# A change to a kernel

A Trainium2 kernel in Tile. Each change is traced through the code before it is run; then its result is given, and at the end why.

## The inputs

From the reference program:

~~~python
D_MODEL = 2048
BATCH = 1
SEQ = 256
DEPTH = 2
HEAD_DIM = 128
N_HEADS_A = 8
N_HEADS_B = 8
Q_BLOCK = 128
MOBA_BLOCK = 256
MOBA_TOPK = 3
MOBA_Q_CHUNK = 64
N_BUCKETS = 32
MAX_DISTANCE = 128
MLA_HEADS = 16
MLA_Q_RANK = 512
MLA_KV_RANK = 512
MLA_NOPE = 128
MLA_ROPE = 64
MLA_V = 128
ROPE_THETA = 10000.0
D_FF = -(-8 * D_MODEL // (3 * 256)) * 256
DEEPNORM_ALPHA = (2 * DEPTH) ** 0.25
DEEPNORM_BETA = (8 * DEPTH) ** -0.25
N_EVEN = (DEPTH + 1) // 2
N_ODD = DEPTH // 2
DA = N_HEADS_A * HEAD_DIM
DB = N_HEADS_B * HEAD_DIM
AB_SPLITS = (DA, 2 * DA, 3 * DA, 3 * DA + N_HEADS_A,
             3 * DA + N_HEADS_A + DB, 3 * DA + N_HEADS_A + 2 * DB)
AB_IN = 3 * DA + N_HEADS_A + 3 * DB
AB_OUT = DA + DB
MLA_IN = MLA_Q_RANK + MLA_KV_RANK + MLA_ROPE
kernel_name = "fox_moba_mla_deepnorm_hybrid"
_drawn_inputs = setup_inputs
def setup_inputs(seed: int = 0) -> dict:
    key = jax.random.key(seed)
    ks = jax.random.split(key, 16)
    f32 = jnp.float32
    def w(k, shape, fan_in, gain=1.0):
        return jax.random.normal(k, shape, f32) * (gain * fan_in ** -0.5)
    x = jax.random.normal(ks[0], (BATCH, SEQ, D_MODEL), f32)
    ab_w_in = w(ks[1], (N_EVEN, D_MODEL, AB_IN), D_MODEL)
    ab_forget_bias = 3.0 + 0.1 * jax.random.normal(ks[2], (N_EVEN, N_HEADS_A), f32)
    ab_w_out = w(ks[3], (N_EVEN, AB_OUT, D_MODEL), AB_OUT, DEEPNORM_BETA)
    rel_bias = 0.2 * jax.random.normal(ks[4], (N_BUCKETS, N_HEADS_B), f32)
    mla_w_in = w(ks[5], (N_ODD, D_MODEL, MLA_IN), D_MODEL)
    mla_q_norm = 1.0 + 0.02 * jax.random.normal(ks[6], (N_ODD, MLA_Q_RANK), f32)
    mla_kv_norm = 1.0 + 0.02 * jax.random.normal(ks[7], (N_ODD, MLA_KV_RANK), f32)
    mla_w_uq = w(ks[8], (N_ODD, MLA_Q_RANK, MLA_HEADS * (MLA_NOPE + MLA_ROPE)), MLA_Q_RANK)
    mla_w_ukv = w(ks[9], (N_ODD, MLA_KV_RANK, MLA_HEADS * (MLA_NOPE + MLA_V)), MLA_KV_RANK)
    mla_w_out = w(ks[10], (N_ODD, MLA_HEADS * MLA_V, D_MODEL), MLA_HEADS * MLA_V, DEEPNORM_BETA)
    ffn_w_gate = w(ks[11], (DEPTH, D_MODEL, D_FF), D_MODEL)
    ffn_w_up = w(ks[12], (DEPTH, D_MODEL, D_FF), D_MODEL)
    ffn_w_down = w(ks[13], (DEPTH, D_FF, D_MODEL), D_FF, DEEPNORM_BETA)
    ln_g = 1.0 + 0.02 * jax.random.normal(ks[14], (DEPTH, 2, D_MODEL), f32)
    ln_b = 0.02 * jax.random.normal(ks[15], (DEPTH, 2, D_MODEL), f32)
    return {"x": x, "ab_w_in": ab_w_in, "ab_forget_bias": ab_forget_bias,
            "ab_w_out": ab_w_out, "rel_bias": rel_bias, "mla_w_in": mla_w_in,
            "mla_q_norm": mla_q_norm, "mla_kv_norm": mla_kv_norm, "mla_w_uq": mla_w_uq,
            "mla_w_ukv": mla_w_ukv, "mla_w_out": mla_w_out, "ffn_w_gate": ffn_w_gate,
            "ffn_w_up": ffn_w_up, "ffn_w_down": ffn_w_down, "ln_g": ln_g, "ln_b": ln_b}
def setup_inputs(seed=0):
    import zlib
    import numpy as np
    out = dict(_drawn_inputs(seed))
    spreads = {}
    factors = {'ab_forget_bias': 64.0, 'rel_bias': 6.364, 'mla_q_norm': 8.0, 'mla_kv_norm': 8.0}
    for name, (base, spread) in spreads.items():
        noise = np.random.default_rng([zlib.crc32(name.encode()), seed]).standard_normal(out[name].shape)
        drawn = base * np.exp(spread * noise) if base else spread * noise
        out[name] = __import__('jax').numpy.asarray(drawn.astype(out[name].dtype))
    for name, factor in factors.items():
        out[name] = (out[name] * factor).astype(out[name].dtype)
    return out
~~~

## The kernel

This version passes the check below. Parts that the changes do not touch are left out, as marked.

~~~python
import math
from contextlib import ExitStack
import concourse.bass as bass
import concourse.tile as tile
from concourse import mybir
from concourse.masks import make_identity
from concourse._compat import with_exitstack
F32 = mybir.dt.float32
F32R = mybir.dt.float32r
AF = mybir.ActivationFunctionType
ALU = mybir.AluOpType
P = 128
S = 256
D = 2048
DFF = 5632
ALPHA = 4 ** 0.25
BIG = 1.0e30
HPMAX = 1040
NRAW = 5
NW = 9
LEAD = 5
GAPS = (2, 2, 2)
QA, KA, VA, FA, QB, KB, VB = 0, 1024, 2048, 3072, 3080, 4104, 5128
C_R1, C_UU, C_MA, C_COS, C_SIN, C_OH, C_N = 0, 256, 512, 768, 896, 1024, 1280
class Chunk:
    def __init__(self, name, xs, kslots, subs, src, tags=("mm",)):
        self.name = name
        self.xs = xs
        self.kslots = kslots
        self.subs = subs
        self.src = src
        self.tags = tags
        self.nh = len(kslots) // 2
        self.n = sum(n for n, _ in subs) if subs else 0
        self.ps = {}
        self.done = None
@with_exitstack
def trunk_kernel(ctx: ExitStack, tc: tile.TileContext, x, ab_w_in, b_f, ab_w_out,
# ... lines 39 to 41 left out
    PSUM = bass.MemoryType.PSUM
    const = ctx.enter_context(tc.tile_pool(name="const", bufs=1))
    feed = ctx.enter_context(tc.tile_pool(name="feed", bufs=1))
    psum = ctx.enter_context(tc.tile_pool(name="psum", bufs=1, space=PSUM))
    dram = ctx.enter_context(tc.tile_pool(name="dram", bufs=1, space=bass.MemoryType.DRAM))
    ctx.enter_context(tc.manual_schedule())
    XH = const.tile([P, 16, S], F32R, name="XH")
    XL = const.tile([P, 16, S], F32R, name="XL")
    YH = const.tile([P, 16, S], F32R, name="YH")
    YL = const.tile([P, 16, S], F32R, name="YL")
    ident = const.tile([P, P], F32, name="ident")
    R1 = const.tile([P, 256], F32R, name="R1")
    UU = const.tile([P, 256], F32, name="UU")
    MA = const.tile([P, 256], F32, name="MA")
    COS = const.tile([P, 2, 64], F32, name="COS")
    SIN = const.tile([P, 2, 64], F32, name="SIN")
    LFH = const.tile([P, 2, 8], F32R, name="LFH")
    LFL = const.tile([P, 2, 8], F32, name="LFL")
    neghalf = const.tile([P, 1], F32, name="neghalf")
    xs_d = dram.tile([S, D], F32, name="xs_d")
    t_d = dram.tile([8, P, 384], F32, name="t_d")
    make_identity(nc, ident)
    nc.gpsimd.memset(neghalf, -0.5)
    cnt = [0]
    def uid(s):
        cnt[0] += 1
        return f"{s}{cnt[0]}"
    def ptile(tag):
        return psum.tile([P, 512], F32, name=uid(tag), tag=tag,
                         bufs={"mm": 4, "att": 2, "tp": 2}[tag])
    def hilo(hi, lo, src):
        nc.scalar.activation(hi, src, AF.Copy)
        nc.vector.tensor_tensor(lo, src, hi.bitcast(F32), op=ALU.subtract)
    def mm3(o, lh, ll, rh, rl, start, stop):
        nc.tensor.matmul(o, lh, rh, start=start, stop=False)
        nc.tensor.matmul(o, lh, rl, start=False, stop=False)
        nc.tensor.matmul(o, ll, rh, start=False, stop=stop)
    visits = []
    chunks = {}
    def add_chunk(name, xs, kslots, srcs, tags=None):
        subs = []
        o = 0
        for n in srcs[0]:
            subs.append((n, o))
            o += n
        c = Chunk(name, xs, kslots, subs, srcs[1], tags or ("mm",) * len(subs))
        c.n = o
        chunks[name] = c
        return c
    def kmajor(c, hs=None):
        for h in (range(c.nh) if hs is None else hs):
            visits.append((c, h, (0, 1)))
    def lead_end(c):
        kmajor(c, range(c.nh - LEAD))
        for t in (0, 1):
            for h in range(c.nh - LEAD, c.nh):
                visits.append((c, h, (t,)))
    def lead_begin(c):
        for t in (0, 1):
            for h in range(LEAD):
                visits.append((c, h, (t,)))
        kmajor(c, range(LEAD, c.nh))
    def rows(w, k0, cols):
        return [(o, n, w[k0:k0 + 256, c0:c0 + n].rearrange("(k p) c -> p k c", p=P))
                for o, n, c0 in cols]
    K16 = list(range(16))
    w0 = ab_w_in[0]
    for g in range(4):
        q0, k0, v0 = ((QA, KA, VA) if g < 2 else (QB, KB, VB))
        h4 = (g % 2) * 4
        if g == 0:
            c = add_chunk("v0", "X", K16, ([260, 260], lambda h: rows(
                w0, h * 256, [(0, 512, VA), (512, 8, FA)])), ("mm", "att"))
        else:
            c = add_chunk(f"v{g}", "X", K16, ([512], lambda h, a=v0 + h4 * P: rows(
                w0, h * 256, [(0, 512, a)])))
        kmajor(c)
        for u in range(2):
# ... lines 120 to 122 left out
            kmajor(c)
    def w_out_part(pre, w):
        cs = [add_chunk(f"{pre}{c}", "Y", K16, ([512], lambda h, c=c: rows(
            w, h * 256, [(0, 512, c * 512)]))) for c in range(4)]
# ... lines 127 to 132 left out
    GROUPS = ((0, 1, 2), (3, 4, 5, 6), (7, 8, 9, 10))
# ... lines 134 to 177 left out
    for i, (c, h, toks) in enumerate(visits):
        if (c.name, h) not in pid:
            pid[c.name, h] = len(pieces)
            pieces.append((c, h))
        last_use[c.name, h] = i
    raws, wts = {}, {}
    def feed_dma(j):
        if j >= len(pieces):
            return
        c, h = pieces[j]
        r = feed.tile([P, HPMAX], F32, name=uid("raw"), tag="raw", bufs=NRAW)
        v = r[:, :2 * c.n].rearrange("p (k c) -> p k c", k=2)
        for o, n, src in c.src(h):
            nc.sync.dma_start(v[:, :, o:o + n], src)
        raws[j] = r
    use_pool = set()
    def feed_split(j):
        if j >= len(pieces):
            return
        c, h = pieces[j]
        r = raws.pop(j)
        wh = feed.tile([P, HPMAX], F32R, name=uid("wh"), tag="wh", bufs=NW)
        wl = feed.tile([P, HPMAX], F32R, name=uid("wl"), tag="wl", bufs=NW)
        n = 2 * c.n
        nc.scalar.activation(wh[:, :n], r[:, :n], AF.Copy)
        eng = nc.gpsimd if j in use_pool else nc.vector
        eng.tensor_tensor(wl[:, :n], r[:, :n], wh[:, :n].bitcast(F32), op=ALU.subtract)
        wts[j] = (wh[:, :n].rearrange("p (k c) -> p k c", k=2),
                  wl[:, :n].rearrange("p (k c) -> p k c", k=2))
    fs = {}
    def feed_more(lim):
        while fs["nsp"] < min(lim, len(pieces)):
            feed_split(fs["nsp"])
            fs["nsp"] += 1
            while fs["nd"] < len(pieces) and fs["nd"] - fs["nsp"] < NRAW:
                feed_dma(fs["nd"])
                fs["nd"] += 1
    def emit_visit(i):
        c, h, toks = visits[i]
        j = pid[c.name, h]
        wh, wl = wts[j]
        ah, al = (XH, XL) if c.xs == "X" else (YH, YL)
        for t in toks:
            if t not in c.ps:
                c.ps[t] = [ptile(tag) for tag in c.tags]
        for kk in range(2):
            slot = c.kslots[2 * h + kk]
            for t in toks:
                ts_ = slice(t * P, (t + 1) * P)
                for si, (n, o) in enumerate(c.subs):
                    mm3(c.ps[t][si][:, :n], ah[:, slot, ts_], al[:, slot, ts_],
                        wh[:, kk, o:o + n], wl[:, kk, o:o + n],
                        start=(h == 0 and kk == 0), stop=(h == c.nh - 1 and kk == 1))
    chains = []
    early, late = [], []
    def flush(fns):
        todo, fns[:] = list(fns), []
        for fn in todo:
            fn()
    head_state = {}
    def run_chains(i, cap, depth):
        left = dict(cap)
        for ch in list(chains):
            if i < ch["ready"]:
                continue
            prev = head_state.get(ch["head"] - depth, 99)
            if prev < ch["stage"] + 2:
                continue
            fn, res, gap = ch["fns"][ch["stage"]]
            if left[res] == 0:
                continue
            left[res] -= 1
            fn()
            ch["stage"] += 1
            ch["ready"] = i + gap
            last = ch["stage"] == len(ch["fns"])
            head_state[ch["head"]] = 99 if last else ch["stage"]
            if last:
                chains.remove(ch)
    def add_chain(head, fns, ready):
        chains.append({"head": head, "fns": fns, "stage": 0, "ready": ready})
        head_state[head] = 0
    after = {}
    def at(key, fn):
        after.setdefault(key, []).append(fn)
    hold = {}
    pools = {}
    def open_pool(nm):
        es = ExitStack()
        pools[nm] = (es, es.enter_context(tc.tile_pool(name=uid(nm), bufs=1)))
        return pools[nm][1]
    def close_pool(nm):
        pools.pop(nm)[0].close()
    def transposes(srcs):
        tp = ptile("tp")
        for i, s_ in enumerate(srcs):
            nc.tensor.transpose(tp[:, i * P:(i + 1) * P], s_, ident)
        return tp
    def softmax_stage(pool, bufs, head, sp, mask_t, st):
        pt = pool.tile([P, 384], F32, name=uid("P"), tag="P", bufs=bufs)
        sm = pool.tile([P, 8], F32, name=uid("sm"), tag="sm", bufs=bufs)
        for q, (a, b) in enumerate(((0, 128), (128, 384))):
            m = mask_t[:, 128:256] if q == 0 else mask_t
            nc.vector.tensor_tensor_reduce(
                out=pt[:, a:b], in0=sp[:, a:b], in1=m, scale=1.0, scalar=-3.0e38,
                op0=ALU.add, op1=ALU.max, accum_out=sm[:, q:q + 1])
        nc.vector.tensor_scalar(sm[:, 2:4], sm[:, 0:2], -1.0, None, op0=ALU.mult)
        def norm():
            nc.vector.reciprocal(sm[:, 6:8], sm[:, 4:6])
            for q, (a, b) in enumerate(((0, 128), (128, 384))):
                nc.vector.tensor_scalar(pt[:, a:b], pt[:, a:b], sm[:, 6 + q:7 + q], None,
                                        op0=ALU.mult)
        def exps():
            for q, (a, b) in enumerate(((0, 128), (128, 384))):
                nc.scalar.activation(pt[:, a:b], pt[:, a:b], AF.Exp, bias=sm[:, 2 + q:3 + q],
                                     accum_out=sm[:, 4 + q:5 + q])
            early.append(norm)
        late.append(exps)
        st["P"] = pt
    def make_head(pool, bufs, slot, srcs, mask_fn, vget, extra=None, pre=None):
        st = {}
        def s0():
            tp = transposes(srcs())
            qh = pool.tile([P, 512], F32R, name=uid("qkh"), tag="qkh", bufs=bufs)
            ql = pool.tile([P, 512], F32R, name=uid("qkl"), tag="qkl", bufs=bufs)
            hilo(qh, ql, tp)
            st["qk"] = (qh, ql)
            if pre is not None:
                pre(st)
        def s1():
            qh, ql = st["qk"]
            sp = ptile("att")
            for q, (a, b) in enumerate(((0, 128), (128, 384))):
                n = b - a
                qs = slice(q * P, (q + 1) * P)
                mm3(sp[:, a:b], qh[:, qs], ql[:, qs], qh[:, 256:256 + n], ql[:, 256:256 + n],
                    True, extra is None)
                if extra is not None:
                    extra(st, sp, q, a, b)
            softmax_stage(pool, bufs, slot, sp, mask_fn(), st)
        def s2():
            pt = st["P"]
            tp = transposes([pt[:, i * P:(i + 1) * P] for i in range(3)])
            ph = pool.tile([P, 384], F32R, name=uid("ph"), tag="ph", bufs=bufs)
            pl = pool.tile([P, 384], F32R, name=uid("pl"), tag="pl", bufs=bufs)
            hilo(ph, pl, tp[:, :384])
            st["PT"] = (ph, pl)
        def s3():
            ph, pl = st["PT"]
            yp = ptile("att")
            v0h, v0l = vget(0)
            v1h, v1l = vget(1)
            mm3(yp[:, 0:256], v0h, v0l, ph[:, 0:256], pl[:, 0:256], True, False)
            mm3(yp[:, 128:256], v1h, v1l, ph[:, 256:384], pl[:, 256:384], False, True)
            hilo(YH[:, slot, :], YL[:, slot, :], yp[:, :256])
        return [(s0, "tp", GAPS[0]), (s1, "att", GAPS[1]), (s2, "tp", GAPS[2]),
                (s3, "att", 1)]
    apool = open_pool("ab")
    T = {}
    vt = {}
    ZL = apool.tile([P, 2, 8], F32, name="ZL")
    BF = apool.tile([P, 8], F32, name="BF")
    def load_consts():
        ctile = feed.tile([P, HPMAX], F32, name="ctile", tag="raw", bufs=NRAW)
        oh = apool.tile([P, 256], F32, name="oh", tag="T", bufs=2)[:32, :]
        rb = apool.tile([32, 8], F32, name="rb")
        nc.sync.dma_start(ctile[:, :256], cst[:, C_R1:C_R1 + 256])
        nc.sync.dma_start(UU, cst[:, C_UU:C_UU + 256])
        nc.sync.dma_start(MA, cst[:, C_MA:C_MA + 256])
        nc.sync.dma_start(COS, cst[:, C_COS:C_COS + 128].rearrange("p (t c) -> p t c", t=2))
        nc.sync.dma_start(SIN, cst[:, C_SIN:C_SIN + 128].rearrange("p (t c) -> p t c", t=2))
        nc.sync.dma_start(oh, cst[:32, C_OH:C_OH + 256])
        nc.sync.dma_start(rb, rel_bias)
        nc.gpsimd.tensor_copy(R1, ctile[:, :256])
        return oh, rb
    def toeplitz_prep(oh, rb):
        fp = ptile("tp")
        nc.tensor.matmul(fp[:8, :256], rb, oh, start=True, stop=True)
        fr = apool.tile([P, 384], F32, name="fr", tag="P", bufs=2)[:8, :]
        nc.gpsimd.memset(fr[:, 256:384], -BIG)
        nc.scalar.activation(fr[:, :256], fp[:8, :256], AF.Copy)
        nc.sync.dma_start(t_d, fr.unsqueeze(1).broadcast_to([8, P, 384]))
    def load_T(hb):
        tt = apool.tile([P, 256], F32, name=uid("T"), tag="T", bufs=2)
        nc.sync.dma_start(tt, bass.AP(tensor=t_d.tensor, offset=t_d.offset + hb * P * 384 + 127,
                                      ap=[[383, P], [1, 256]]))
        T[hb] = tt
    def log_forget(ps):
        w = apool.tile([P, 6, 16], F32, name="lfw")
        z, e, s_, s2, pp, az = (w[:, i, :] for i in range(6))
# ... lines 368 to 372 left out
        nc.vector.tensor_scalar(s_, e, 2.0, None, op0=ALU.add)
        nc.vector.reciprocal(s_, s_)
        nc.vector.tensor_tensor(s_, e, s_, op=ALU.mult)
        nc.vector.tensor_tensor(s2, s_, s_, op=ALU.mult)
        nc.vector.tensor_scalar(pp, s2, 1.0 / 17.0, None, op0=ALU.mult)
        for k in (15, 13, 11, 9, 7, 5, 3):
            nc.vector.scalar_tensor_tensor(pp, pp, 1.0 / k, s2, op0=ALU.add, op1=ALU.mult)
        nc.vector.scalar_tensor_tensor(pp, pp, 1.0, s_, op0=ALU.add, op1=ALU.mult)
        nc.vector.tensor_scalar(pp, pp, 2.0, None, op0=ALU.mult)
        lf = ZL.rearrange("p t h -> p (t h)")
        nc.vector.scalar_tensor_tensor(lf, z, 0.0, pp, op0=ALU.min, op1=ALU.subtract)
        hilo(LFH, LFL, ZL)
    def v_evac(g, c):
        def done(t):
            if t == 0:
                vt[g] = (apool.tile([P, 2, 512], F32R, name=uid("vh"), tag="vh", bufs=2),
                         apool.tile([P, 2, 512], F32R, name=uid("vl"), tag="vl", bufs=2))
            vh, vl = vt[g]
            if g == 0:
                if t == 1:
                    for tt in range(2):
                        hilo(vh[:, tt, :260], vl[:, tt, :260], c.ps[tt][0][:, :260])
                        hilo(vh[:, tt, 260:512], vl[:, tt, 260:512], c.ps[tt][1][:, :252])
                    log_forget(c.ps)
            else:
                hilo(vh[:, t, :], vl[:, t, :], c.ps[t][0])
        return done
    SC0 = 128 ** -0.5
    def head_ab(hd, qk, u):
        isA = hd < 8
        g = hd // 4
        vcol = slice((hd % 4) * P, (hd % 4 + 1) * P)
        hb = hd - 8
        def srcs():
            return [qk[:, 0, u * P:(u + 1) * P], qk[:, 1, u * P:(u + 1) * P],
                    qk[:, 0, 256 + u * P:256 + (u + 1) * P],
                    qk[:, 1, 256 + u * P:256 + (u + 1) * P]]
        def vget(t):
            return vt[g][0][:, t, vcol], vt[g][1][:, t, vcol]
        def pre(st):
            lh = apool.tile([P, 384], F32R, name=uid("Lh"), tag="Lh", bufs=2)
            ll = apool.tile([P, 384], F32R, name=uid("Ll"), tag="Ll", bufs=2)
            for o, lf in ((lh, LFH.bitcast(F32)), (ll, LFL)):
                nc.gpsimd.tensor_scalar(o[:, 0:256], UU, lf[:, 0, hd:hd + 1], None, op0=ALU.mult)
                nc.gpsimd.tensor_scalar(o[:, 256:384], UU[:, 0:128], lf[:, 1, hd:hd + 1], None,
                                        op0=ALU.mult)
            st["L"] = (lh, ll)
        def extra(st, sp, q, a, b):
            lh, ll = st["L"]
            G = R1[:, 128:256]
            if q == 0:
                nc.tensor.matmul(sp[:, 0:128], lh[:, 0:128], G, start=False, stop=False)
                nc.tensor.matmul(sp[:, 0:128], ll[:, 0:128], G, start=False, stop=True)
            else:
                nc.tensor.matmul(sp[:, 128:256], lh[:, 128:256], G, start=False, stop=False)
                nc.tensor.matmul(sp[:, 128:256], ll[:, 128:256], G, start=False, stop=False)
                nc.tensor.matmul(sp[:, 128:384], lh[:, 256:384], R1, start=False, stop=False)
                nc.tensor.matmul(sp[:, 128:384], ll[:, 256:384], R1, start=False, stop=True)
        return make_head(apool, 2, hd, srcs, (lambda: MA) if isA else (lambda: T[hb]), vget,
                         extra if isA else None, pre if isA else None)
    def qk_evac(g, u, c):
        def done(t):
            if t == 0:
                c.tok = apool.tile([P, 2, 512], F32, name=uid("qk"), tag="qk", bufs=1)
            nc.scalar.activation(c.tok[:, t, 0:256], c.ps[t][0][:, 0:256], AF.Copy, scale=SC0)
            nc.scalar.activation(c.tok[:, t, 256:512], c.ps[t][0][:, 256:512], AF.Copy)
            if t == 1:
                for v in range(2):
                    hd = g * 4 + u * 2 + v
                    add_chain(hd, head_ab(hd, c.tok, v), cur[0] + 1)
                    if hd >= 8:
                        load_T(hd - 8)
        return done
    cur = [0]
    for g in range(4):
        chunks[f"v{g}"].done = v_evac(g, chunks[f"v{g}"])
# ... lines 449 to 451 left out
    def open_ffn(layer, src):
        fp = open_pool("ffn")
        ff["pool"] = fp
        ff["X"] = fp.tile([P, 2, D], F32, name=uid("X"), tag="X")
        ff["G"] = fp.tile([P, D], F32, name=uid("G"), tag="G")
        ff["B"] = fp.tile([P, D], F32, name=uid("B"), tag="B")
        ff["st"] = fp.tile([P, 2, 4, 6], F32, name=uid("st"), tag="st")
        ff["mv"] = fp.tile([P, 2, 8], F32, name=uid("mv"), tag="mv")
# ... lines 460 to 463 left out
    def load_gb(layer, i):
        nc.sync.dma_start(ff["G"], ln_g[layer, i:i + 1, :].broadcast_to([P, D]))
        nc.sync.dma_start(ff["B"], ln_b[layer, i:i + 1, :].broadcast_to([P, D]))
    def residual(ps, t, n, first, stats):
        xb = ff["X"][:, t, n * 512:(n + 1) * 512]
# ... lines 469 to 474 left out
    def ln_norm(t, final, mid=None):
        X, G, B = ff["X"], ff["G"], ff["B"]
# ... lines 477 to 499 left out
    def ln_T(t, n):
        X = ff["X"]
        tp = transposes([X[:, t, n * 512 + k * P:n * 512 + (k + 1) * P] for k in range(4)])
        sl = (slice(None), slice(4 * n, 4 * n + 4), slice(t * P, (t + 1) * P))
        hilo(XH[sl], XL[sl], tp.rearrange("p (k c) -> p k c", k=4))
    def setup_ln(c3, nxt, final=False, post=None):
        b0 = c3.nh - LEAD
        def mid():
            if fs["nsp"] < len(pieces):
                use_pool.add(fs["nsp"])
                feed_more(fs["nsp"] + 1)
# ... lines 511 to 530 left out
        at((nxt.name, LEAD - 1, (1,)), lambda: ln_T(1, 3))
    def w_out_done(pre):
        for n in range(4):
            c = chunks[f"{pre}{n}"]
            c.done = lambda t, c=c, n=n: residual(c.ps[t][0], t, n, True, True)
    def ffn_done(layer):
        for gi, grp in enumerate(GROUPS):
            for li, f in enumerate(grp):
                cg, cu = chunks[f"g{layer}_{f}"], chunks[f"u{layer}_{f}"]
                hs = {}
                def g_done(t, cg=cg, hs=hs):
                    hs[t] = ff["pool"].tile([P, 512], F32, name=uid("s"), tag="s", bufs=4)
                    nc.scalar.activation(hs[t], cg.ps[t][0], AF.Silu)
                def u_done(t, cu=cu, hs=hs):
                    nc.vector.tensor_tensor(hs[t], hs[t], cu.ps[t][0], op=ALU.mult)
                def h_T(t, hs=hs, li=li):
                    tp = transposes([hs[t][:, k * P:(k + 1) * P] for k in range(4)])
                    sl = (slice(None), slice(4 * li, 4 * li + 4), slice(t * P, (t + 1) * P))
                    hilo(YH[sl], YL[sl], tp.rearrange("p (k c) -> p k c", k=4))
# ... lines 550 to 562 left out
    def spill(t):
        nc.sync.dma_start(xs_d[t * P:(t + 1) * P, :], ff["X"][:, t, :])
# ... lines 565 to 570 left out
    ml = {}
    def open_mla():
        ml["a"] = open_pool("mla")
        pre = ml["p"] = open_pool("mpre")
        ml["gq"] = pre.tile([P, 512], F32, name="gq")
        ml["gk"] = pre.tile([P, 512], F32, name="gk")
        nc.sync.dma_start(ml["gq"], q_g[0:1, :].broadcast_to([P, 512]))
        nc.sync.dma_start(ml["gk"], kv_g[0:1, :].broadcast_to([P, 512]))
        ml["ss"] = pre.tile([P, 2, 8], F32, name="ss")
        ml["lat"] = [pre.tile([P, 512], F32, name=f"lat{i}") for i in range(4)]
        ml["kr"] = pre.tile([P, 2, 2, P], F32, name="krt")
        ml["k0"] = pre.tile([P, 2, 64], F32, name="kr0")
        ml["k1"] = pre.tile([P, 2, 64], F32, name="kr1")
        nc.gpsimd.memset(ml["kr"], 0.0)
    def rms_scale(t, i):
        ss = ml["ss"]
        nc.vector.tensor_scalar(ss[:, t, 4 + i:5 + i], ss[:, t, i:i + 1], 1.0 / 512, 1e-6,
                                op0=ALU.mult, op1=ALU.add)
        nc.gpsimd.tensor_tensor(ss[:, t, 6 + i:7 + i], ss[:, t, 4 + i:5 + i], neghalf, op=ALU.pow)
        return ss[:, t, 6 + i:7 + i]
    def m0_done(t):
# ... lines 592 to 596 left out
    def m1_done(t):
        nc.scalar.activation(ml["lat"][2 + t][:, :288], chunks["m1"].ps[t][0][:, :288], AF.Square,
                             accum_out=ml["ss"][:, t, 1:2])
    def m2_done(t):
# ... lines 601 to 612 left out
        if t == 1:
            k0, k1, kr = ml["k0"], ml["k1"], ml["kr"]
            nc.gpsimd.tensor_tensor(k1[:, :, 0:32], k0[:, :, 32:64], SIN[:, :, 0:32], op=ALU.mult)
            nc.gpsimd.tensor_tensor(k1[:, :, 32:64], k0[:, :, 0:32], SIN[:, :, 32:64], op=ALU.mult)
            nc.gpsimd.tensor_tensor(k0, k0, COS, op=ALU.mult)
            nc.gpsimd.tensor_tensor(kr[:, 0, :, 0:64], k0, k1, op=ALU.add)
            nc.gpsimd.tensor_tensor(kr[:, 1, :, 64:128], k0, k1, op=ALU.add)
    def lat_T(i, t):
        la = ml["lat"][2 * i + t]
        tp = transposes([la[:, k * P:(k + 1) * P] for k in range(4)])
        sl = (slice(None), slice(4 * i, 4 * i + 4), slice(t * P, (t + 1) * P))
        hilo(XH[sl], XL[sl], tp.rearrange("p (k c) -> p k c", k=4))
    def kr_T():
        kr = ml["kr"]
        tp = transposes([kr[:, e, t, :] for e in range(2) for t in range(2)])
        hilo(XH[:, 14:16, :], XL[:, 14:16, :], tp.rearrange("p (k c) -> p k c", k=2))
        close_pool("mpre")
        ml["h"] = open_pool("mhd")
    chunks["m0"].done = m0_done
# ... lines 632 to 638 left out
    qtok, ktok = {}, {}
    def uq_done(p, c):
        def done(t):
            if t == 0:
                qtok[p] = (ml["a"].tile([P, 2, 2, 192], F32, name=uid("qt"), tag="qt", bufs=2),
                           ml["a"].tile([P, 2, 2, 64], F32, name=uid("qr"), tag="qr", bufs=2))
            q = qtok[p][0]
            nc.scalar.activation(q[:, t].rearrange("p h c -> p (h c)"), c.ps[t][0][:, :384],
                                 AF.Copy, scale=SC1)
            if t == 1:
                qr = qtok[p][1]
                tmp = ml["a"].tile([P, 2, 2, 64], F32, name=uid("qm"), tag="qm", bufs=1)
                for tt in range(2):
                    qx = q[:, tt, :, 128:192]
                    sa = SIN[:, tt, 0:32].unsqueeze(1).broadcast_to([P, 2, 32])
                    sb = SIN[:, tt, 32:64].unsqueeze(1).broadcast_to([P, 2, 32])
                    ca = COS[:, tt, :].unsqueeze(1).broadcast_to([P, 2, 64])
                    nc.gpsimd.tensor_tensor(tmp[:, tt, :, 0:32], qx[:, :, 32:64], sa, op=ALU.mult)
                    nc.gpsimd.tensor_tensor(tmp[:, tt, :, 32:64], qx[:, :, 0:32], sb, op=ALU.mult)
                    nc.gpsimd.tensor_tensor(qx, qx, ca, op=ALU.mult)
                    nc.gpsimd.tensor_tensor(qr[:, tt], qx, tmp[:, tt], op=ALU.add)
                add_chain(200 + 4 * p, [(lambda: rope_T(p), "tp", 1)], cur[0] + (2 if p else 4))
        return done
    qrope = {}
    def rope_T(p):
        qr = qtok[p][1]
        tp = transposes([qr[:, t].rearrange("p h c -> p (h c)") for t in range(2)])
        rh = ml["h"].tile([P, 256], F32R, name=uid("rh"), tag="rh", bufs=2)
        rl = ml["h"].tile([P, 256], F32R, name=uid("rl"), tag="rl", bufs=2)
        hilo(rh, rl, tp[:, :256])
        qrope[p] = (rh, rl)
    def head_mla(hd):
        p, u = hd // 2, hd % 2
        q, qr = qtok[p]
        k = ktok[p]
        def srcs():
            return [q[:, 0, u, 0:128], q[:, 1, u, 0:128], k[:, 0, u, :], k[:, 1, u, :]]
        def extra(st, sp, qi, a, b):
            rh, rl = qrope[p]
            qs = slice(qi * P, (qi + 1) * P)
            mm3(sp[:, a:b], rh[:, qs], rl[:, qs], XH[:, 14 + u, 0:b - a], XL[:, 14 + u, 0:b - a],
                False, True)
        def vget(t):
            s_ = 8 + 2 * (p % 3) + t
            return XH[:, s_, u * P:(u + 1) * P], XL[:, s_, u * P:(u + 1) * P]
        return make_head(ml["h"], 3, hd, srcs, lambda: MA, vget, extra)
    def kv_done(p, c):
        def done(t):
            if t == 0:
                ktok[p] = ml["a"].tile([P, 2, 2, P], F32, name=uid("kt"), tag="kt", bufs=2)
            kv = c.ps[t][0].rearrange("p (h c) -> p h c", h=2)
            nc.scalar.activation(ktok[p][:, t], kv[:, :, 0:128], AF.Copy)
            s_ = 8 + 2 * (p % 3) + t
            hilo(XH[:, s_, :].rearrange("p (h c) -> p h c", h=2),
                 XL[:, s_, :].rearrange("p (h c) -> p h c", h=2), kv[:, :, 128:256])
            if t == 1:
                for u in range(2):
                    hd = 2 * p + u
                    add_chain(100 + hd, head_mla(hd), cur[0] + 1)
        return done
    for p in range(8):
        chunks[f"uq{p}"].done = uq_done(p, chunks[f"uq{p}"])
        chunks[f"kv{p}"].done = kv_done(p, chunks[f"kv{p}"])
    xview = x[0].rearrange("(t p) c -> p t c", p=P)
    xb = {}
    def load_x(b):
        v = apool.tile([P, 2, 512], F32, name=uid("xb"), tag=("vh", "vl")[b % 2], bufs=2)
        nc.sync.dma_start(v, xview[:, :, b * 512:(b + 1) * 512])
        xb[b] = v
    def x_T(b):
        for t in range(2):
            tp = transposes([xb[b][:, t, k * P:(k + 1) * P] for k in range(4)])
            sl = (slice(None), slice(4 * b, 4 * b + 4), slice(t * P, (t + 1) * P))
            hilo(XH[sl], XL[sl], tp.rearrange("p (k c) -> p k c", k=4))
    load_x(0)
    feed_dma(0)
    feed_dma(1)
    load_x(1)
    feed_dma(2)
    x_T(0)
    feed_split(0)
    feed_dma(3)
    feed_split(1)
    load_x(2)
    x_T(1)
    feed_split(2)
    feed_dma(4)
    load_x(3)
    feed_split(3)
    feed_dma(5)
    nc.sync.dma_start(BF, b_f[0:1, :].broadcast_to([P, 8]))
    fs.update(nsp=4, nd=6)
    for i, (c, h, toks) in enumerate(visits):
        cur[0] = i
        emit_visit(i)
        flush(early)
        if h == c.nh - 1 and c.done is not None:
            for t in toks:
                c.done(t)
        if c.name == "v0" and h in (1, 3):
            x_T(2 if h == 1 else 3)
        for fn in after.get((c.name, h, toks), ()):
            fn()
        if c.name == "qk00" and h == 1:
            cc = load_consts()
        if c.name == "qk01" and h == 6:
            toeplitz_prep(*cc)
        if chains:
            if "ab" in pools:
                run_chains(i, {"tp": 1, "att": 1}, 2)
            else:
                run_chains(i, {"tp": 2, "att": 1}, 3)
        if last_use[c.name, h] == i:
            j = pid[c.name, h]
            feed_more(min(j + NW + 1, 5 + (3 * i) // 2, hold.get((c.name, h, toks), 10 ** 6)))
        flush(late)
        if c.name in ("oa0", "oa1", "om0", "om1") and not chains and not ff.get(c.name[:2]):
            pre = c.name[:2]
            ff[pre] = True
            if pre == "oa":
                close_pool("ab")
                open_ffn(0, x[0])
# ... lines 761 to 769 left out
_INS = ["x", "ab_w_in", "ab_forget_bias", "ab_w_out", "rel_bias", "mla_w_in", "mla_q_norm",
        "mla_kv_norm", "mla_w_uq", "mla_w_ukv", "mla_w_out", "ffn_w_gate", "ffn_w_up",
        "ffn_w_down", "ln_g", "ln_b"]
def _constants():
    import numpy as np
    c = np.zeros((P, C_N), np.float32)
    j = np.arange(P)[:, None]
    s = np.arange(P)[None, :]
    c[:, C_R1:C_R1 + 128] = 1.0
    c[:, C_R1 + 128:C_R1 + 256] = (j > s)
    c[:, C_UU:C_UU + 128] = (j <= s)
    c[:, C_UU + 128:C_UU + 256] = 1.0
    c[:, C_MA + 128:C_MA + 256] = np.where(s > j, np.float32(-BIG), np.float32(0.0))
    inv = np.float32(10000.0) ** (-np.arange(0, 64, 2, dtype=np.float32) / np.float32(64))
    ang = np.arange(S, dtype=np.float32)[:, None] * inv[None, :].astype(np.float32)
    cos, sin = np.cos(ang), np.sin(ang)
    for t in range(2):
        r = slice(t * P, (t + 1) * P)
        c[:, C_COS + t * 64:C_COS + t * 64 + 64] = np.concatenate([cos[r], cos[r]], 1)
        c[:, C_SIN + t * 64:C_SIN + t * 64 + 64] = np.concatenate([-sin[r], sin[r]], 1)
# ... lines 790 to 797 left out
def kernel(**inputs):
# ... lines 799 to 805 left out
    for name, a in [(n, _np.ascontiguousarray(inputs[n])) for n in _INS] + [("cst", _constants())]:
        arrays[f"in_{name}_dram"] = a
        args.append(nc.dram_tensor(f"in_{name}_dram", a.shape, _mybir.dt.from_np(a.dtype),
                                   kind="ExternalInput").ap())
    args.append(nc.dram_tensor("out_0_dram", (1, S, D), F32, kind="ExternalOutput").ap())
# ... lines 811 to 815 left out
~~~

## The check

Each version is built for the chip and then run in the instruction-level simulator with its race detector on. The run must end, and the outputs must be finite and agree with the reference within bounds. A version can fail by a data race, a semaphore race, a deadlock, NaN or inf, wrong values, a read of memory that it has not written, or a refusal by the build. The simulator fills memory that was never written with NaN and refuses most reads of bytes that still belong to an earlier tile. Tile gives a tile its slot at its first write; tiles of one tag take their slots in the order in which the code first writes them, while other ready work may be reordered; a deadlock over slots is found when the kernel is built.

## Change 1, to the kernel above

~~~diff
--- before.py
+++ after.py
@@ -19,9 +19,11 @@
 NRAW = 5
 NW = 9
 LEAD = 5
+NWARM = 13
 GAPS = (2, 2, 2)
 QA, KA, VA, FA, QB, KB, VB = 0, 1024, 2048, 3072, 3080, 4104, 5128
-C_R1, C_UU, C_MA, C_COS, C_SIN, C_OH, C_N = 0, 256, 512, 768, 896, 1024, 1280
+C_UU, C_MA, C_COS, C_SIN, C_OH, C_FX, C_N = 0, 256, 512, 640, 768, 1024, 1040
+HB4 = (4, 0, 8, 12)
 class Chunk:
     def __init__(self, name, xs, kslots, subs, src, tags=("mm",)):
         self.name = name
@@ -50,18 +52,17 @@
     YH = const.tile([P, 16, S], F32R, name="YH")
     YL = const.tile([P, 16, S], F32R, name="YL")
     ident = const.tile([P, P], F32, name="ident")
-    R1 = const.tile([P, 256], F32R, name="R1")
+    identr = const.tile([P, P], F32R, name="identr")
     UU = const.tile([P, 256], F32, name="UU")
     MA = const.tile([P, 256], F32, name="MA")
     COS = const.tile([P, 2, 64], F32, name="COS")
     SIN = const.tile([P, 2, 64], F32, name="SIN")
-    LFH = const.tile([P, 2, 8], F32R, name="LFH")
-    LFL = const.tile([P, 2, 8], F32, name="LFL")
     neghalf = const.tile([P, 1], F32, name="neghalf")
     xs_d = dram.tile([S, D], F32, name="xs_d")
     t_d = dram.tile([8, P, 384], F32, name="t_d")
     make_identity(nc, ident)
     nc.gpsimd.memset(neghalf, -0.5)
+    nc.gpsimd.tensor_copy(identr, ident)
     cnt = [0]
     def uid(s):
         cnt[0] += 1
@@ -108,10 +109,10 @@
     w0 = ab_w_in[0]
     for g in range(4):
         q0, k0, v0 = ((QA, KA, VA) if g < 2 else (QB, KB, VB))
-        h4 = (g % 2) * 4
+        h4 = HB4[g] % 8
         if g == 0:
             c = add_chunk("v0", "X", K16, ([260, 260], lambda h: rows(
-                w0, h * 256, [(0, 512, VA), (512, 8, FA)])), ("mm", "att"))
+                w0, h * 256, [(0, 520, VA + 512)])), ("mm", "att"))
         else:
             c = add_chunk(f"v{g}", "X", K16, ([512], lambda h, a=v0 + h4 * P: rows(
                 w0, h * 256, [(0, 512, a)])))
@@ -181,17 +182,18 @@
             pieces.append((c, h))
         last_use[c.name, h] = i
     raws, wts = {}, {}
-    def feed_dma(j):
+    def feed_dma(j, halves=False):
         if j >= len(pieces):
             return
         c, h = pieces[j]
         r = feed.tile([P, HPMAX], F32, name=uid("raw"), tag="raw", bufs=NRAW)
         v = r[:, :2 * c.n].rearrange("p (k c) -> p k c", k=2)
         for o, n, src in c.src(h):
-            nc.sync.dma_start(v[:, :, o:o + n], src)
+            for k in ((slice(0, 1), slice(1, 2)) if halves else (slice(0, 2),)):
+                nc.sync.dma_start(v[:, k, o:o + n], src[:, k, :])
         raws[j] = r
     use_pool = set()
-    def feed_split(j):
+    def feed_split(j, halves=False):
         if j >= len(pieces):
             return
         c, h = pieces[j]
@@ -199,9 +201,10 @@
         wh = feed.tile([P, HPMAX], F32R, name=uid("wh"), tag="wh", bufs=NW)
         wl = feed.tile([P, HPMAX], F32R, name=uid("wl"), tag="wl", bufs=NW)
         n = 2 * c.n
-        nc.scalar.activation(wh[:, :n], r[:, :n], AF.Copy)
         eng = nc.gpsimd if j in use_pool else nc.vector
-        eng.tensor_tensor(wl[:, :n], r[:, :n], wh[:, :n].bitcast(F32), op=ALU.subtract)
+        for a, b in (((0, c.n), (c.n, n)) if halves else ((0, n),)):
+            nc.scalar.activation(wh[:, a:b], r[:, a:b], AF.Copy)
+            eng.tensor_tensor(wl[:, a:b], r[:, a:b], wh[:, a:b].bitcast(F32), op=ALU.subtract)
         wts[j] = (wh[:, :n].rearrange("p (k c) -> p k c", k=2),
                   wl[:, :n].rearrange("p (k c) -> p k c", k=2))
     fs = {}
@@ -221,6 +224,8 @@
             if t not in c.ps:
                 c.ps[t] = [ptile(tag) for tag in c.tags]
         for kk in range(2):
+            if kk == 1 and i in mids:
+                mids[i]()
             slot = c.kslots[2 * h + kk]
             for t in toks:
                 ts_ = slice(t * P, (t + 1) * P)
@@ -244,9 +249,10 @@
             if prev < ch["stage"] + 2:
                 continue
             fn, res, gap = ch["fns"][ch["stage"]]
-            if left[res] == 0:
-                continue
-            left[res] -= 1
+            if res is not None:
+                if left[res] == 0:
+                    continue
+                left[res] -= 1
             fn()
             ch["stage"] += 1
             ch["ready"] = i + gap
@@ -272,6 +278,11 @@
         tp = ptile("tp")
         for i, s_ in enumerate(srcs):
             nc.tensor.transpose(tp[:, i * P:(i + 1) * P], s_, ident)
+        return tp
+    def transposes_r(srcs):
+        tp = psum.tile([P, 512], F32R, name=uid("tpr"), tag="tp", bufs=2)
+        for i, s_ in enumerate(srcs):
+            nc.tensor.transpose(tp[:, i * P:(i + 1) * P], s_, identr)
         return tp
     def softmax_stage(pool, bufs, head, sp, mask_t, st):
         pt = pool.tile([P, 384], F32, name=uid("P"), tag="P", bufs=bufs)
@@ -336,24 +347,41 @@
     T = {}
     vt = {}
     ZL = apool.tile([P, 2, 8], F32, name="ZL")
+    LF4 = apool.tile([P, 2, 32], F32, name="LF4")
     BF = apool.tile([P, 8], F32, name="BF")
+    FX = {}
+    def fox_prep():
+        cp = ptile("tp")
+        nc.tensor.matmul(cp[:32, 0:256], LF4[:, 0, :], UU, start=True, stop=False)
+        nc.tensor.matmul(cp[:32, 128:256], LF4[:, 1, :], UU[:, 0:128], start=False, stop=True)
+        ch = apool.tile([32, 256], F32R, name="ch", tag="R", bufs=2)
+        cl = apool.tile([32, 256], F32, name="cl", tag="cl")
+        C = FX["C"] = apool.tile([32, 256], F32R, name="foxC")
+        B = FX["B"] = apool.tile([32, 256], F32, name="foxB")
+        m = FX["m"]
+        hilo(ch, cl, cp[:32, :256])
+        for o, i in ((C, 0), (B, 3)):
+            nc.vector.tensor_scalar(o, cl, m[:, i + 1:i + 2], m[:, i + 2:i + 3], op0=ALU.mult,
+                                    op1=ALU.add)
+            nc.vector.scalar_tensor_tensor(o, ch.bitcast(F32), m[:, i:i + 1], o.bitcast(F32),
+                                           op0=ALU.mult, op1=ALU.add)
     def load_consts():
-        ctile = feed.tile([P, HPMAX], F32, name="ctile", tag="raw", bufs=NRAW)
         oh = apool.tile([P, 256], F32, name="oh", tag="T", bufs=2)[:32, :]
         rb = apool.tile([32, 8], F32, name="rb")
-        nc.sync.dma_start(ctile[:, :256], cst[:, C_R1:C_R1 + 256])
+        FX["m"] = apool.tile([32, 16], F32, name="foxm")
+        nc.sync.dma_start(FX["m"], cst[:32, C_FX:C_FX + 16])
         nc.sync.dma_start(UU, cst[:, C_UU:C_UU + 256])
-        nc.sync.dma_start(MA, cst[:, C_MA:C_MA + 256])
+        nc.gpsimd.memset(MA[:, 0:128], 0.0)
+        nc.sync.dma_start(MA[:, 128:256], cst[:, C_MA:C_MA + 128])
         nc.sync.dma_start(COS, cst[:, C_COS:C_COS + 128].rearrange("p (t c) -> p t c", t=2))
         nc.sync.dma_start(SIN, cst[:, C_SIN:C_SIN + 128].rearrange("p (t c) -> p t c", t=2))
         nc.sync.dma_start(oh, cst[:32, C_OH:C_OH + 256])
         nc.sync.dma_start(rb, rel_bias)
-        nc.gpsimd.tensor_copy(R1, ctile[:, :256])
         return oh, rb
     def toeplitz_prep(oh, rb):
         fp = ptile("tp")
         nc.tensor.matmul(fp[:8, :256], rb, oh, start=True, stop=True)
-        fr = apool.tile([P, 384], F32, name="fr", tag="P", bufs=2)[:8, :]
+        fr = apool.tile([8, 384], F32, name="fr")
         nc.gpsimd.memset(fr[:, 256:384], -BIG)
         nc.scalar.activation(fr[:, :256], fp[:8, :256], AF.Copy)
         nc.sync.dma_start(t_d, fr.unsqueeze(1).broadcast_to([8, P, 384]))
@@ -381,7 +409,8 @@
         nc.vector.tensor_scalar(pp, pp, 2.0, None, op0=ALU.mult)
         lf = ZL.rearrange("p t h -> p (t h)")
         nc.vector.scalar_tensor_tensor(lf, z, 0.0, pp, op0=ALU.min, op1=ALU.subtract)
-        hilo(LFH, LFL, ZL)
+        nc.gpsimd.tensor_copy(LF4.rearrange("p t (r h) -> p t r h", r=4),
+                              ZL.unsqueeze(2).broadcast_to([P, 2, 4, 8]))
     def v_evac(g, c):
         def done(t):
             if t == 0:
@@ -398,9 +427,8 @@
                 hilo(vh[:, t, :], vl[:, t, :], c.ps[t][0])
         return done
     SC0 = 128 ** -0.5
-    def head_ab(hd, qk, u):
+    def head_ab(hd, g, qk, u):
         isA = hd < 8
-        g = hd // 4
         vcol = slice((hd % 4) * P, (hd % 4 + 1) * P)
         hb = hd - 8
         def srcs():
@@ -410,24 +438,12 @@
         def vget(t):
             return vt[g][0][:, t, vcol], vt[g][1][:, t, vcol]
         def pre(st):
-            lh = apool.tile([P, 384], F32R, name=uid("Lh"), tag="Lh", bufs=2)
-            ll = apool.tile([P, 384], F32R, name=uid("Ll"), tag="Ll", bufs=2)
-            for o, lf in ((lh, LFH.bitcast(F32)), (ll, LFL)):
-                nc.gpsimd.tensor_scalar(o[:, 0:256], UU, lf[:, 0, hd:hd + 1], None, op0=ALU.mult)
-                nc.gpsimd.tensor_scalar(o[:, 256:384], UU[:, 0:128], lf[:, 1, hd:hd + 1], None,
-                                        op0=ALU.mult)
-            st["L"] = (lh, ll)
+            r = apool.tile([32, 256], F32R, name=uid("R"), tag="R", bufs=2)
+            nc.gpsimd.tensor_scalar(r, FX["B"], FX["m"][:, 6 + hd:7 + hd], None, op0=ALU.mult)
+            st["R"] = r
         def extra(st, sp, q, a, b):
-            lh, ll = st["L"]
-            G = R1[:, 128:256]
-            if q == 0:
-                nc.tensor.matmul(sp[:, 0:128], lh[:, 0:128], G, start=False, stop=False)
-                nc.tensor.matmul(sp[:, 0:128], ll[:, 0:128], G, start=False, stop=True)
-            else:
-                nc.tensor.matmul(sp[:, 128:256], lh[:, 128:256], G, start=False, stop=False)
-                nc.tensor.matmul(sp[:, 128:256], ll[:, 128:256], G, start=False, stop=False)
-                nc.tensor.matmul(sp[:, 128:384], lh[:, 256:384], R1, start=False, stop=False)
-                nc.tensor.matmul(sp[:, 128:384], ll[:, 256:384], R1, start=False, stop=True)
+            nc.tensor.matmul(sp[:, a:b], FX["C"][:, q * P:(q + 1) * P], st["R"][:, :b - a],
+                             start=False, stop=True)
         return make_head(apool, 2, hd, srcs, (lambda: MA) if isA else (lambda: T[hb]), vget,
                          extra if isA else None, pre if isA else None)
     def qk_evac(g, u, c):
@@ -438,8 +454,8 @@
             nc.scalar.activation(c.tok[:, t, 256:512], c.ps[t][0][:, 256:512], AF.Copy)
             if t == 1:
                 for v in range(2):
-                    hd = g * 4 + u * 2 + v
-                    add_chain(hd, head_ab(hd, c.tok, v), cur[0] + 1)
+                    hd = HB4[g] + u * 2 + v
+                    add_chain(g * 4 + u * 2 + v, head_ab(hd, g, c.tok, v), cur[0] + 1)
                     if hd >= 8:
                         load_T(hd - 8)
         return done
@@ -578,10 +594,9 @@
         nc.sync.dma_start(ml["gk"], kv_g[0:1, :].broadcast_to([P, 512]))
         ml["ss"] = pre.tile([P, 2, 8], F32, name="ss")
         ml["lat"] = [pre.tile([P, 512], F32, name=f"lat{i}") for i in range(4)]
-        ml["kr"] = pre.tile([P, 2, 2, P], F32, name="krt")
+        ml["kr"] = pre.tile([P, 2, 2, P], F32R, name="krt")
         ml["k0"] = pre.tile([P, 2, 64], F32, name="kr0")
         ml["k1"] = pre.tile([P, 2, 64], F32, name="kr1")
-        nc.gpsimd.memset(ml["kr"], 0.0)
     def rms_scale(t, i):
         ss = ml["ss"]
         nc.vector.tensor_scalar(ss[:, t, 4 + i:5 + i], ss[:, t, i:i + 1], 1.0 / 512, 1e-6,
@@ -615,8 +630,12 @@
             nc.gpsimd.tensor_tensor(k1[:, :, 0:32], k0[:, :, 32:64], SIN[:, :, 0:32], op=ALU.mult)
             nc.gpsimd.tensor_tensor(k1[:, :, 32:64], k0[:, :, 0:32], SIN[:, :, 32:64], op=ALU.mult)
             nc.gpsimd.tensor_tensor(k0, k0, COS, op=ALU.mult)
-            nc.gpsimd.tensor_tensor(kr[:, 0, :, 0:64], k0, k1, op=ALU.add)
-            nc.gpsimd.tensor_tensor(kr[:, 1, :, 64:128], k0, k1, op=ALU.add)
+            nc.gpsimd.tensor_tensor(k0, k0, k1, op=ALU.add)
+            for u in range(2):
+                nc.scalar.activation(kr[:, 0, :, u * 64:u * 64 + 64], k0, AF.Copy)
+                nc.gpsimd.tensor_tensor(kr[:, 1, :, u * 64:u * 64 + 64], k0,
+                                        kr[:, 0, :, u * 64:u * 64 + 64].bitcast(F32),
+                                        op=ALU.subtract)
     def lat_T(i, t):
         la = ml["lat"][2 * i + t]
         tp = transposes([la[:, k * P:(k + 1) * P] for k in range(4)])
@@ -624,8 +643,9 @@
         hilo(XH[sl], XL[sl], tp.rearrange("p (k c) -> p k c", k=4))
     def kr_T():
         kr = ml["kr"]
-        tp = transposes([kr[:, e, t, :] for e in range(2) for t in range(2)])
-        hilo(XH[:, 14:16, :], XL[:, 14:16, :], tp.rearrange("p (k c) -> p k c", k=2))
+        tp = transposes_r([kr[:, e, t, :] for e in range(2) for t in range(2)])
+        nc.scalar.activation(XH[:, 14:16, :], tp.rearrange("p (k c) -> p k c", k=2).bitcast(F32),
+                             AF.Copy)
         close_pool("mpre")
         ml["h"] = open_pool("mhd")
     chunks["m0"].done = m0_done
@@ -657,16 +677,24 @@
                     nc.gpsimd.tensor_tensor(tmp[:, tt, :, 32:64], qx[:, :, 0:32], sb, op=ALU.mult)
                     nc.gpsimd.tensor_tensor(qx, qx, ca, op=ALU.mult)
                     nc.gpsimd.tensor_tensor(qr[:, tt], qx, tmp[:, tt], op=ALU.add)
-                add_chain(200 + 4 * p, [(lambda: rope_T(p), "tp", 1)], cur[0] + (2 if p else 4))
+                add_chain(200 + 4 * p, [(lambda: rope_split(p), None, 1),
+                                        (lambda: rope_T(p), "tp", 1)], cur[0] + (1 if p else 3))
         return done
     qrope = {}
+    def rope_split(p):
+        qr = qtok[p][1]
+        qs = ml["a"].tile([P, 2, 2, 2, 64], F32R, name=uid("qs"), tag="qs", bufs=1)
+        nc.scalar.activation(qs[:, :, :, 0, :], qr, AF.Copy)
+        nc.gpsimd.tensor_tensor(qs[:, :, :, 1, :], qr, qs[:, :, :, 0, :].bitcast(F32),
+                                op=ALU.subtract)
+        qrope[p] = qs
     def rope_T(p):
-        qr = qtok[p][1]
-        tp = transposes([qr[:, t].rearrange("p h c -> p (h c)") for t in range(2)])
-        rh = ml["h"].tile([P, 256], F32R, name=uid("rh"), tag="rh", bufs=2)
-        rl = ml["h"].tile([P, 256], F32R, name=uid("rl"), tag="rl", bufs=2)
-        hilo(rh, rl, tp[:, :256])
-        qrope[p] = (rh, rl)
+        qs = qrope[p]
+        tp = transposes_r([qs[:, t, u].rearrange("p a c -> p (a c)") for u in range(2)
+                           for t in range(2)])
+        rh = ml["h"].tile([P, 2, 256], F32R, name=uid("rh"), tag="rh", bufs=2)
+        nc.scalar.activation(rh, tp.rearrange("p (u c) -> p u c", u=2).bitcast(F32), AF.Copy)
+        qrope[p] = rh
     def head_mla(hd):
         p, u = hd // 2, hd % 2
         q, qr = qtok[p]
@@ -674,10 +702,9 @@
         def srcs():
             return [q[:, 0, u, 0:128], q[:, 1, u, 0:128], k[:, 0, u, :], k[:, 1, u, :]]
         def extra(st, sp, qi, a, b):
-            rh, rl = qrope[p]
-            qs = slice(qi * P, (qi + 1) * P)
-            mm3(sp[:, a:b], rh[:, qs], rl[:, qs], XH[:, 14 + u, 0:b - a], XL[:, 14 + u, 0:b - a],
-                False, True)
+            rh = qrope[p][:, u, qi * P:(qi + 1) * P]
+            nc.tensor.matmul(sp[:, a:b], rh, XH[:, 14, 0:b - a], start=False, stop=False)
+            nc.tensor.matmul(sp[:, a:b], rh, XH[:, 15, 0:b - a], start=False, stop=True)
         def vget(t):
             s_ = 8 + 2 * (p % 3) + t
             return XH[:, s_, u * P:(u + 1) * P], XL[:, s_, u * P:(u + 1) * P]
@@ -701,33 +728,35 @@
         chunks[f"kv{p}"].done = kv_done(p, chunks[f"kv{p}"])
     xview = x[0].rearrange("(t p) c -> p t c", p=P)
     xb = {}
-    def load_x(b):
-        v = apool.tile([P, 2, 512], F32, name=uid("xb"), tag=("vh", "vl")[b % 2], bufs=2)
-        nc.sync.dma_start(v, xview[:, :, b * 512:(b + 1) * 512])
-        xb[b] = v
-    def x_T(b):
-        for t in range(2):
-            tp = transposes([xb[b][:, t, k * P:(k + 1) * P] for k in range(4)])
-            sl = (slice(None), slice(4 * b, 4 * b + 4), slice(t * P, (t + 1) * P))
-            hilo(XH[sl], XL[sl], tp.rearrange("p (k c) -> p k c", k=4))
-    load_x(0)
-    feed_dma(0)
+    def load_x(b, half=None):
+        if b not in xb:
+            xb[b] = apool.tile([P, 2, 512], F32, name=uid("xb"), tag=("vh", "vl")[b % 2], bufs=2)
+        lo, hi = {None: (0, 512), 0: (0, 256), 1: (256, 512)}[half]
+        nc.sync.dma_start(xb[b][:, :, lo:hi], xview[:, :, b * 512 + lo:b * 512 + hi])
+    def x_T(h):
+        v = xb[h // 2]
+        o = (h % 2) * 256
+        tp = transposes([v[:, t, o + k * P:o + (k + 1) * P] for k in range(2) for t in range(2)])
+        sl = (slice(None), slice(2 * h, 2 * h + 2), slice(None))
+        hilo(XH[sl], XL[sl], tp.rearrange("p (k c) -> p k c", k=2))
+    mids = {i: (lambda i=i: x_T(i + 1)) for i in range(7)}
+    warm = psum.tile([P, 512], F32, name="warm", tag="tp", bufs=2)
+    load_x(0, 0)
+    feed_dma(0, True)
+    load_x(0, 1)
     feed_dma(1)
     load_x(1)
     feed_dma(2)
+    feed_dma(3)
+    load_x(2)
+    feed_dma(4)
+    for _ in range(NWARM):
+        nc.tensor.transpose(warm[:, 0:P], ident, ident)
     x_T(0)
-    feed_split(0)
-    feed_dma(3)
-    feed_split(1)
-    load_x(2)
-    x_T(1)
-    feed_split(2)
-    feed_dma(4)
+    feed_split(0, True)
     load_x(3)
-    feed_split(3)
-    feed_dma(5)
     nc.sync.dma_start(BF, b_f[0:1, :].broadcast_to([P, 8]))
-    fs.update(nsp=4, nd=6)
+    fs.update(nsp=1, nd=5)
     for i, (c, h, toks) in enumerate(visits):
         cur[0] = i
         emit_visit(i)
@@ -735,12 +764,12 @@
         if h == c.nh - 1 and c.done is not None:
             for t in toks:
                 c.done(t)
-        if c.name == "v0" and h in (1, 3):
-            x_T(2 if h == 1 else 3)
         for fn in after.get((c.name, h, toks), ()):
             fn()
         if c.name == "qk00" and h == 1:
             cc = load_consts()
+        if c.name == "qk00" and h == 6:
+            fox_prep()
         if c.name == "qk01" and h == 6:
             toeplitz_prep(*cc)
         if chains:
@@ -750,7 +779,7 @@
                 run_chains(i, {"tp": 2, "att": 1}, 3)
         if last_use[c.name, h] == i:
             j = pid[c.name, h]
-            feed_more(min(j + NW + 1, 5 + (3 * i) // 2, hold.get((c.name, h, toks), 10 ** 6)))
+            feed_more(min(j + NW + 1, 2 + (3 * i) // 2, hold.get((c.name, h, toks), 10 ** 6)))
         flush(late)
         if c.name in ("oa0", "oa1", "om0", "om1") and not chains and not ff.get(c.name[:2]):
             pre = c.name[:2]
@@ -775,11 +804,15 @@
     c = np.zeros((P, C_N), np.float32)
     j = np.arange(P)[:, None]
     s = np.arange(P)[None, :]
-    c[:, C_R1:C_R1 + 128] = 1.0
-    c[:, C_R1 + 128:C_R1 + 256] = (j > s)
+    r = np.arange(32)
+    for i, v in enumerate((r < 8, (r >= 8) & (r < 16), r >= 16,
+                           -1.0 * ((r >= 16) & (r < 24)), -1.0 * (r >= 24), r < 16)):
+        c[:32, C_FX + i] = v
+    for h in range(8):
+        c[:32, C_FX + 6 + h] = (r % 8 == h)
     c[:, C_UU:C_UU + 128] = (j <= s)
     c[:, C_UU + 128:C_UU + 256] = 1.0
-    c[:, C_MA + 128:C_MA + 256] = np.where(s > j, np.float32(-BIG), np.float32(0.0))
+    c[:, C_MA:C_MA + 128] = np.where(s > j, np.float32(-BIG), np.float32(0.0))
     inv = np.float32(10000.0) ** (-np.arange(0, 64, 2, dtype=np.float32) / np.float32(64))
     ang = np.arange(S, dtype=np.float32)[:, None] * inv[None, :].astype(np.float32)
     cos, sin = np.cos(ang), np.sin(ang)
~~~

### Trace

1. Hunks in order.
- Constants: NWARM, HB4, new column map; C_R1 is dropped, C_FX added.
- Tiles: R1, LFH, LFL removed; identr [128,128] F32R added.
- v0: one 520-column source at VA+512; h4 comes from HB4.
- feed_dma and feed_split gain halves; emit_visit gains mids.
- run_chains accepts res None; transposes_r writes F32R tiles of tag "tp".
- fox_prep, LF4, FX, ch, cl, foxC, foxB, foxm; own `fr`; Lh/Ll become R.
- head_ab takes g; chain numbers become positions.
- MLA rope: kr is F32R and holds hi/lo; qs is new (tag "qs", one buffer); rh is [P,2,256].
- Prologue: x_T over eight parts, warm transposes, nsp=1, nd=5, pacing base 2.
- _constants: new columns.

2. Column map: UU 0..255, MA 256..383, COS 512..639, SIN 640..767, OH 768..1023, FX 1024..1039, end 1040. No ranges overlap. FX uses columns 0..5 and 6+h up to 13, inside the 16 loaded. Part of _constants is left out, the OH fill among it. MA's left half is zeroed by `nc.gpsimd.memset(MA[:, 0:128], 0.0)` and its right half loaded, so both mask reads find written bytes.

3. v0 columns: VA+512 = 2560, 520 wide, ends at 3080. That is V heads 4..7 followed by FA 3072..3079. The sub-tiles are 260+260, so V ends at column 252 of the second and forget logits are 252..259, as before. log_forget's read is left out. Group 0 is heads 4..7 and group 1 heads 0..3; `vt[g]` with `hd % 4` picks the right column. The qk chunk's column line is left out; h4 is the value it has available. YH slot stays hd, while the chain key is g*4+u*2+v, so the depth-2 test still sees consecutive keys. Groups 2 and 3 keep heads 8..15.

4. Does the feed run short? The prologue DMAs pieces 0..4 into five raw slots and splits piece 0. Visit 0: lim=min(10,2)=2, split 1, then DMA 5 and 6 into the slots of pieces 0 and 1 (nd-nsp becomes 5). Visit 1: lim 3, split 2. Visit 2: lim 5, split 3 and 4. Visit i needs wts[i]: after visit i-1 the limit is 2, 3, 5, 6..., always at least i+1. From i=16 the first term j+10 governs, and piece i+9 takes the wh slot of piece i, whose last use has been emitted. Halves cover 0..519 and 520..1039, all of both pieces. No wait points forward.

5. x_T: part h reads xb[h//2] at offset (h%2)*256, and writes `XH[:, 2h:2h+2, :]` with columns k*256+t*128, matching `k=2`. x_T(0) precedes the loop; visit i emits x_T(i+1) between kk=0 and kk=1, for i=0..6. Visit i reads slots 2i and 2i+1, already written. The last, x_T(7), comes in visit 6 and fills 14,15 for visit 7. xb tiles 0..3 take two vh and two vl slots without reuse, and load_x(3) is emitted before the loop. v0's vh tile is first written after x_T(1), so its slot frees.

6. PSUM: v0 holds two mm and both att banks; x_T uses the two tp banks. Warm writes one tp tile thirteen times from ident, which is made earlier, and no one reads it. Its last accessor is a transpose, so x_T(1) can take the slot. The tp rotation has no cycle.

7. Forget arithmetic: cp first gets LF4[:,0].T @ UU, the running sum in 0..127 and the full tile-0 sum in 128..255. The second matmul adds tile 1's running sum to 128..255 without clearing; per the Trainium skill's PSUM page a matmul without first_mm adds where bits are set, and the first matmul set them. LF4 repeats eight heads four times in index r*8+h.
C rows: ch for r<8, cl for 8..15, one above. B rows: one below 16, -ch for 16..23, -cl above. R masks r%8==hd. The product is ch_q+cl_q-ch_s-cl_s, the former sum over s<j<=q. Rows hi and lo keep the precision.

8. Who writes these first? m and UU arrive by load_consts at qk00 h=1; LF4 at v0's end; fox_prep runs at qk00 h=6; the first `pre` comes after qk00 h=7. ch and R share a tag of two; ch is finished inside fox_prep, and R(hd) is read in s1 under the depth that Lh had. All operands start at partition 0 with K=32; the two pointer scalars of one instruction are both F32, as the VectorE page asks. GpSimd touches only SBUF in the new lines.

9. Group flags: s1's product leaves stop False, one K=32 matmul closes each q. q=1's start clears the bank's bits only after q=0's group ended, so the q=0 data stand.

10. MLA keys: k0 becomes the rotated key, then kr e=0 gets hi and e=1 gets lo, each in both 64-column halves. All [2,2,128] is written, so dropping the memset leaves no unwritten byte. XH slot 14 holds hi twice, 15 lo twice. Query: qs[:,t,u] is hi then lo; rh column u*256+t*128. The two matmuls give (qhi+qlo)·khi and (qhi+qlo)·klo: complete. XL slots 14 and 15 are no longer read by extra; V uses slots 8..13.

11. Chain timing: does a head read qrope while it is still qs? Split runs at cur+1, rope_T at cur+2 (3 and 4 for p=0), the visits at which rope_T was due before. Key 200+4p-3 is never another key, so the depth test does not block it. The MLA visit order is left out, but the due visit is unchanged. F32R transposes read F32R data with identr and write F32R, the input dtype, as the PSUM page requires.

12. Space in bytes. Const: 65536 + 4128 = 69664; feed: 20800 + 74880 = 95680. MLA: ml["a"] 15360, mhd 30304; total 211008. The ab pool: qk 4096, vh/vl 16384, qkh/qkl 8192, P 3072, sm 64, ph/pl 6144, T 2048, ZL 64, LF4 256, BF 32, lfw 384, rb 32, foxm 64, R 2048, cl 1024, C and B 2048, fr 1536 = 47488. Total 212832 against 212992 (224 less 16 KiB, SBUF page). The old figure is 212640, so 192 bytes more. It fits by the printed lines, narrowly; the page's figure is approximate.

13. Weighing: no fault was found in order, values or slots. The riskiest new access is visit i+1's read of XH slots written mid-visit, closed by `if kk == 1 and i in mids: mids[i]()`. The remaining doubt is the narrow space in the ab phase, a refusal by the build if some unprinted tile exists. The forecast is a pass.

Verdict before the run: it passes the check (chance of passing: 83 in 100).

### Result

The version passed the check.

## Why change 1 passed

A near version deadlocked:

~~~text
DeadlockException: Deadlock detected!
Tile t1_658 (needed by I-663, InstTensorScalarPtr from kernel.py::365) is waiting for a slot of tag 'T' of pool 'ab1' (bufs=2); all of that tag's slots are held by cl_657, oh_535.
Tile raw93_671 (needed by I-672, InstDMACopy from kernel.py::193) is waiting for a slot of tag 'raw' of pool 'feed' (bufs=5); all of that tag's slots are held by raw77_576, raw80_595, raw83_614, raw86_621, raw89_639.
If the tiles on a line above must be live at the same time, raise bufs= for their tag or give some of them another tag.
  line 845, in kernel: with _tile.TileContext(nc) as tc:
~~~

From that version to this one:

~~~diff
--- before.py
+++ after.py
@@ -356,6 +356,5 @@
         nc.tensor.matmul(cp[:32, 128:256], LF4[:, 1, :], UU[:, 0:128], start=False, stop=True)
         ch = apool.tile([32, 256], F32R, name="ch", tag="R", bufs=2)
-        cl = apool.tile([P, 256], F32, name="cl", tag="T", bufs=2)[:32, :]
-        t1 = apool.tile([P, 256], F32, name="t1", tag="T", bufs=2)[:32, :]
+        cl = apool.tile([32, 256], F32, name="cl", tag="cl")
         C = FX["C"] = apool.tile([32, 256], F32R, name="foxC")
         B = FX["B"] = apool.tile([32, 256], F32, name="foxB")
@@ -363,8 +362,8 @@
         hilo(ch, cl, cp[:32, :256])
         for o, i in ((C, 0), (B, 3)):
-            nc.vector.tensor_scalar(t1, cl, m[:, i + 1:i + 2], m[:, i + 2:i + 3], op0=ALU.mult,
+            nc.vector.tensor_scalar(o, cl, m[:, i + 1:i + 2], m[:, i + 2:i + 3], op0=ALU.mult,
                                     op1=ALU.add)
-            nc.vector.scalar_tensor_tensor(o, ch.bitcast(F32), m[:, i:i + 1], t1, op0=ALU.mult,
-                                           op1=ALU.add)
+            nc.vector.scalar_tensor_tensor(o, ch.bitcast(F32), m[:, i:i + 1], o.bitcast(F32),
+                                           op0=ALU.mult, op1=ALU.add)
     def load_consts():
         oh = apool.tile([P, 256], F32, name="oh", tag="T", bufs=2)[:32, :]
@@ -383,5 +382,5 @@
         fp = ptile("tp")
         nc.tensor.matmul(fp[:8, :256], rb, oh, start=True, stop=True)
-        fr = apool.tile([P, 384], F32, name="fr", tag="P", bufs=2)[:8, :]
+        fr = apool.tile([8, 384], F32, name="fr")
         nc.gpsimd.memset(fr[:, 256:384], -BIG)
         nc.scalar.activation(fr[:, :256], fp[:8, :256], AF.Copy)
~~~

The easiest place to break is the slots of tag `T`, which has `bufs=2`. `load_consts` writes `oh` in one slot at `qk00`, `h == 1`, and its reader, `nc.tensor.matmul(fp[:8, :256], rb, oh, ...)`, is emitted only at `qk01`, `h == 6`. `fox_prep` runs between them.

The near version put `cl` and `t1` there too. The message names the rule: a tile waits for a slot of its tag, and `cl_657` and `oh_535` hold both. `t1_658` is first written by I-663, which itself reads `cl`, so `cl` cannot be released first. `oh` cannot go either: the heads' `extra` matmuls need `FX["C"]`, made after `t1`, and likely stand ahead of `toeplitz_prep` on TensorE. The `raw93_671` line is likely a consequence: the splits' VectorE subtracts queue behind I-663.

Now `cl = apool.tile([32, 256], F32, name="cl", tag="cl")` leaves `T` with only `oh` until `load_T`. `t1` is gone: `tensor_scalar` writes `o` and `scalar_tensor_tensor` adds to it in place. The row masks do not overlap, so each row's value is still one of ch, cl (both negated in B) or a constant. The message does not involve the move of `fr` off tag `P`.

On a chip. No chip run of this version is shown, and a pass in the simulator leaves that open.

The trace in hindsight. The forecast was right, but the deciding slot question was never asked. Step 8 treats `ch` and `R` on their shared tag and the writers' order; step 12 merely lists `cl` as 1024 bytes apart. Neither says that `T`, with `oh` still unread, has only one slot left for scratch, too few for both `cl` and `t1`.

Step 8 is false in "All operands start at partition 0 with K=32": `fox_prep`'s matmuls take `LF4[:, 0, :]` and `UU`, 128 partitions; of the new matmuls only the one in `extra` has K=32.

The sums of step 12 recount to 212832. Its doubt over space is settled by the pass, for the build. The omitted part of `_constants`, the qk column line and the MLA visit order were left open.

To carry over. When a change adds scratch tiles to an existing tag, list the tiles of that tag still awaiting a later-emitted reader at that point, and check that an instruction which reads one tile and first writes another of the same tag still finds a free slot.
